# A change to a kernel

A Trainium2 kernel in Tile for eight cores. Each change is traced through the code before it is run; then its result is given, and at the end why.

## The inputs

From the reference program:

~~~python
D_MODEL = 2048
BATCH = 1
SEQ = 256
DEPTH = 1
GRID_W = 64
HEAD_DIM = 128
N_Q_HEADS = 16
N_KV_HEADS = 4
Q_BLOCK = 128
ROPE_THETA = 10000.0
ROPE_AXIS_DIM = HEAD_DIM // 2
HGRN_HEADS = D_MODEL // 128
HGRN_EXPAND = 128
HGRN_HEAD_V = D_MODEL // HGRN_HEADS
HGRN_CHUNK = 64
D_FF = 4 * D_MODEL
PLE_DIM = 256
EPS = 1e-6
ATTN_Q = N_Q_HEADS * HEAD_DIM
ATTN_KV = N_KV_HEADS * HEAD_DIM
HGRN_K = HGRN_HEADS * HGRN_EXPAND
HGRN_V = HGRN_HEADS * HGRN_HEAD_V
IN_SPLITS = (ATTN_Q, ATTN_KV, ATTN_KV, HGRN_K, HGRN_K, HGRN_K, HGRN_V, HGRN_V, D_MODEL, D_MODEL)
D_IN = ATTN_Q + 2 * ATTN_KV + 3 * HGRN_K + 2 * HGRN_V + 2 * D_MODEL
kernel_name = "hybrid_gqa_axialrope_hgrn2_bidir_gated_merge"
_drawn_inputs = setup_float32
def setup_float32(seed: int = 0) -> dict:
    key = jax.random.key(0)
    ks = jax.random.split(key, 20)
    f32 = jnp.float32
    nrm = lambda k, shape, scale: jax.random.normal(k, shape, f32) * scale
    gain = lambda k, shape: 1.0 + 0.05 * jax.random.normal(k, shape, f32)
    return {
        "x": jax.random.normal(ks[0], (BATCH, SEQ, D_MODEL), f32),
        "p": jax.random.normal(ks[1], (DEPTH, BATCH, SEQ, PLE_DIM), f32),
        "g_mix": gain(ks[2], (DEPTH, D_MODEL)),
        "w_in": nrm(ks[3], (DEPTH, D_MODEL, D_IN), D_MODEL ** -0.5),
        "g_q": gain(ks[4], (DEPTH, HEAD_DIM)),
        "g_k": gain(ks[5], (DEPTH, HEAD_DIM)),
        "w_o_attn": nrm(ks[6], (DEPTH, ATTN_Q, D_MODEL), ATTN_Q ** -0.5),
        "hgrn_lb": nrm(ks[7], (DEPTH + 1, 2, HGRN_K), 0.5),
        "g_hgrn": gain(ks[8], (DEPTH, HGRN_HEAD_V)),
        "w_o_hgrn": nrm(ks[9], (DEPTH, HGRN_V, D_MODEL), HGRN_V ** -0.5),
        "w_out": nrm(ks[10], (DEPTH, D_MODEL, D_MODEL), D_MODEL ** -0.5),
        "g_mlp": gain(ks[11], (DEPTH, D_MODEL)),
        "w_up": nrm(ks[12], (DEPTH, D_MODEL, D_FF), D_MODEL ** -0.5),
        "w_down": nrm(ks[13], (DEPTH, D_FF, D_MODEL), D_FF ** -0.5),
        "g_ple": gain(ks[14], (DEPTH, D_MODEL)),
        "w_ple_gate": nrm(ks[15], (DEPTH, D_MODEL, D_MODEL), D_MODEL ** -0.5),
        "w_ple": nrm(ks[16], (DEPTH, PLE_DIM, D_MODEL), PLE_DIM ** -0.5),
        "g_final": gain(ks[17], (D_MODEL,)),
    }
def setup_float32(seed=0):
    import zlib
    import numpy as np
    out = dict(_drawn_inputs(seed))
    spreads = {}
    factors = {'g_q': 8.0, 'g_k': 8.0, 'hgrn_lb': 3.826, 'g_hgrn': 3.318, 'g_ple': 26.018}
    for name, (base, spread) in spreads.items():
        noise = np.random.default_rng([zlib.crc32(name.encode()), seed]).standard_normal(out[name].shape)
        drawn = base * np.exp(spread * noise) if base else spread * noise
        out[name] = __import__('jax').numpy.asarray(drawn.astype(out[name].dtype))
    for name, factor in factors.items():
        out[name] = (out[name] * factor).astype(out[name].dtype)
    return out
def setup_inputs():
    return {k: jnp.asarray(v).astype(jnp.bfloat16) for k, v in setup_float32(0).items()}
~~~

## The kernel

This version passes the check below. Parts that the changes do not touch are left out, as marked.

~~~python
import numpy as np
import concourse.bass as bass
from concourse import mybir
from concourse.masks import make_identity
BF = mybir.dt.bfloat16
F32 = mybir.dt.float32
AF = mybir.ActivationFunctionType
ALU = mybir.AluOpType
AX = mybir.AxisListType
S = 256
D = 2048
KT = D // 128
EPS = 1e-6
GRID_W = 64
THETA = 10000.0
GATE_FLOOR = -10.0
SIG_FLOOR = -40.0
OFF = dict(q=0, k=2048, v=2560, qr=3072, ff=5120, fb=7168, i=9216, g=11264, ga=13312, gr=15360)
def input_shard_spec():
    a = ("core_a", "core_b", "hbm")
    return {
        "w_o_attn": (None, None, a),
# ... lines 23 to 33 left out
def rope_consts():
    t = np.arange(S)
    inv = THETA ** (-np.arange(0, 64, 2, dtype=np.float32) / 64.0)
    ar = (t // GRID_W)[:, None].astype(np.float32) * inv[None, :]
    ac = (t % GRID_W)[:, None].astype(np.float32) * inv[None, :]
    c = np.concatenate([np.cos(ar), np.cos(ac)], axis=1)
    s = np.concatenate([np.sin(ar), np.sin(ac)], axis=1)
    cs = np.stack([c, s], axis=1).reshape(2, 128, 2, 64).transpose(1, 0, 2, 3)
    return np.ascontiguousarray(cs.astype(np.float32)).reshape(128, 256)
LEVELS = (64, 32, 16, 8)
def kernel(tc, ins, outs):
    nc = tc.nc
    out = outs[0]
    G = [list(range(8))]
    c_rope = nc.inline_tensor(rope_consts(), name="c_rope")
    c_par = nc.inline_tensor(np.repeat((np.arange(8) % 2).astype(np.float32)[:, None], 128, axis=1), name="c_par")
    with (
        tc.sbuf_pool(name="const", bufs=1) as cp,
        tc.sbuf_pool(name="wts", bufs=8) as wp,
        tc.sbuf_pool(name="rem", bufs=1) as rp,
        tc.sbuf_pool(name="loc", bufs=1) as lp,
        tc.psum_pool(name="mm", bufs=6) as pp,
        tc.psum_pool(name="sm", bufs=2) as sp,
    ):
# ... lines 58 to 61 left out
        def mm_tile(name):
            return pp.tile([128, 512], F32, name=name, tag="mm")
        def sm_tile(name, shape=(128, 512), dt=F32):
            return sp.tile(list(shape), dt, name=name, tag="sm")
        E = mybir.EngineType
        ALL = {E.PE, E.Activation, E.DVE, E.Pool, E.SP}
        def tt(eng, o, a, b, op):
            eng.tensor_tensor(o, a, b, op)
        oa_all = rp.tile([128, 8, 512], BF, name="oa_all")
        oh_all = rp.tile([128, 8, 512], BF, name="oh_all")
        mx_all = [rp.tile([128, 8, 256], BF, name=f"mx_all{b}") for b in range(2)]
        x1_all = [rp.tile([128, 8, 256], BF, name=f"x1_all{b}") for b in range(2)]
        kv_all = mx_all[0]
        x2_all = x1_all
        fin_all = [rp.tile([128, 8, 256], BF, name=f"fin_all{b}") for b in range(2)]
        fs_all = [rp.tile([128, 8, 2], F32, name=f"fs_all{b}") for b in range(2)]
        u_all = [
            [t[:, :, 256 * b:256 * b + 256] for t in (oa_all, oh_all) for b in range(2)],
            [t[:] for t in mx_all + fin_all],
        ]
        ss_all = rp.tile([8, 256], F32, name="ss_all")
        ss_all2 = [rp.tile([8, 128], F32, name=f"ss_allb{b}") for b in range(2)]
        shared = [oa_all, oh_all] + mx_all + x1_all + fin_all + fs_all + [ss_all] + ss_all2
        win = ins["w_in"][0].rearrange("(k p) n -> p k n", p=128)
        with (
            tc.collective(replica_groups=G, shared_outs=[t[:] for t in shared], sems=25) as cc,
            tc.manual_schedule(engines=ALL),
        ):
            sem_i = [0]
            groups_ = {}
            def bcast(dst, src, pattern="R p f -> S p R f", key=None, last=True):
                if key not in groups_:
                    groups_[key] = (cc.sems[sem_i[0]], [], [])
                    sem_i[0] += 1
                sem, incs, dsts = groups_[key]
                incs.append(cc.remote_dma_broadcast_einops(dst, src, remote_sem=sem, repeat=pattern))
                dsts.append(dst)
                if last:
                    cc.wait_inc(sem, sum(incs), acquire=dsts)
                    del groups_[key]
            hT = wp.tile([128, KT, S], BF, name="hT", tag="w")
            nc.vector.memset(hT[:, 0, 0:1], 0.0)
            nc.scalar.preload_act_table_set("natural_log_exp_and_others")
            ident = cp.tile([128, 128], BF, name="ident")
            make_identity(nc, ident[:])
            x_sb = [lp.tile([128, D], BF, name=f"x{i}", tag="t4k", bufs=5) for i in range(2)]
# ... lines 108 to 110 left out
            xown = cp.tile([128, 2, 256], BF, name="xown")
            for i in range(2):
                nc.gpsimd.tensor_copy(xown[:, i], x_sb[i][:, bass.ds(xoff, 256)])
            mask = cp.tile([128, 6, 128], BF, name="mask")
            blk = lp.tile([128, 4, 128], BF, name="blk", tag="t1k", bufs=2)
            nc.gpsimd.memset(blk[:], 1.0)
            for n, b in enumerate(LEVELS):
                v = blk[:, n].rearrange("p (n b) -> p n b", b=b)
                nc.gpsimd.affine_select(out=v, in_=v, compare_op=ALU.is_ge, fill=0.0, base=0, pattern=[[-b, 128 // b], [0, b]], channel_multiplier=1)
                nc.gpsimd.affine_select(out=v, in_=v, compare_op=ALU.is_ge, fill=0.0, base=b - 1, pattern=[[b, 128 // b], [0, b]], channel_multiplier=-1)
            nc.gpsimd.tensor_scalar(mask[:, 0], blk[:, 0], -1.0, 1.0, ALU.mult, ALU.add)
            for n in range(1, 4):
                nc.gpsimd.tensor_tensor(mask[:, n], blk[:, n - 1], blk[:, n], ALU.subtract)
            for n, sg in ((4, 1), (5, -1)):
                nc.gpsimd.affine_select(out=mask[:, n], in_=blk[:, 3], compare_op=ALU.is_ge, fill=0.0, base=0, pattern=[[sg, 128]], channel_multiplier=-sg)
            graw = cp.tile([32, 128], BF, name="graw")
# ... lines 127 to 129 left out
            identf = cp.tile([128, 128], F32, name="identf")
            def after(d, trig):
                if trig is not None:
                    tc.add_manual_dep(
                        d.ins, trig.ins.name,
                        mybir.DependencyInfo(mybir.DependencyClass.Sync, mybir.DependencyReason.DATA), reason="load order",
                    )
            def w_cols(name, off, parts=1):
                w = wp.tile([128, KT, 256], BF, name=name, tag="w")
                n = KT // parts
                for c in range(parts):
                    nc.sync.dma_start(out=w[:, n * c:n * c + n, :], in_=win[:, n * c:n * c + n, bass.ds(pid * 256 + off, 256)])
                return w
            w_ff = w_cols("w_ff", OFF["ff"], 4)
            w_fb = w_cols("w_fb", OFF["fb"], 2)
            rope = lp.tile([128, 2, 2, 64], F32, name="rope", tag="t2k", bufs=6)
            nc.sync.dma_start(out=rope[:].rearrange("p a b c -> p (a b c)"), in_=c_rope[:, :])
            gqk = cp.tile([128, 2, 128], BF, name="gqk")
            nc.sync.dma_start(out=gqk[:, 0, :], in_=ins["g_q"][0].partition_broadcast(128))
            nc.sync.dma_start(out=gqk[:, 1, :], in_=ins["g_k"][0].partition_broadcast(128))
            par = cp.tile([128, 3], F32, name="par")
            nc.sync.dma_start(out=par[:, 0:1], in_=c_par[bass.ds(pid, 1), :].rearrange("o p -> p o"))
            w_qr = w_cols("w_qr", OFF["qr"], 2)
            w_kv = wp.tile([128, KT, 128], BF, name="w_kv", tag="w")
# ... lines 154 to 157 left out
            graw2 = cp.tile([32, 128], BF, name="graw2")
# ... lines 159 to 162 left out
            p_sb = cp.tile([128, 2, 256], BF, name="p_sb")
            nc.sync.dma_start(out=p_sb[:], in_=ins["p"][0, 0].rearrange("(i t) c -> t i c", t=128))
            wple = cp.tile([128, 2, 256], BF, name="wple")
            nc.sync.dma_start(out=wple[:], in_=ins["w_ple"][0].rearrange("(k p) n -> p k n", p=128))
            gfin = cp.tile([128, 256], BF, name="gfin")
            w_ga = wp.tile([128, KT, 256], BF, name="w_ga", tag="w")
            w_gr = wp.tile([128, KT, 256], BF, name="w_gr", tag="w")
            def load_gate(w, key, k0, k1, trig=None):
                after(nc.sync.dma_start(out=w[:, k0:k1], in_=win[:, k0:k1, bass.ds(pid * 256 + OFF[key], 256)]), trig)
            load_gate(w_ga, "ga", 0, 1)
            def w_part(name, key):
                w = wp.tile([128, KT, 256], BF, name=name, tag="w")
                v = ins[key][0].rearrange("(k p) n -> p k n", p=128)
                def load(h, trig):
                    after(nc.sync.dma_start(out=w[:, 8 * h:8 * h + 8], in_=v[:, 8 * h:8 * h + 8, :]), trig)
                return w, load
            def w_full(name, key, trig=None, parts=2):
                w = wp.tile([128, KT, 256], BF, name=name, tag="w")
                n = KT // parts
                v = ins[key][0].rearrange("(k p) n -> p k n", p=128)
                for c in range(parts):
                    after(nc.sync.dma_start(out=w[:, n * c:n * c + n, :], in_=v[:, n * c:n * c + n, :]), trig)
                return w
            w_up, w_dn = [], []
            def load_up_k(w, c, k0, k1, trig):
                after(nc.sync.dma_start(out=w[:, k0:k1], in_=ins["w_up"][0].rearrange("(k p) n -> p k n", p=128)[:, k0:k1, 256 * c:256 * c + 256]), trig)
            def load_up_half(w, c, h, trig):
                after(nc.sync.dma_start(out=w[:, 8 * h:8 * h + 8], in_=ins["w_up"][0].rearrange("(k p) n -> p k n", p=128)[:, 8 * h:8 * h + 8, 256 * c:256 * c + 256]), trig)
            def load_dn(c, trig=None):
                w = wp.tile([128, 2, 8, 256], BF, name=f"w_dn{c}", tag="w")
                v = ins["w_down"][0].rearrange("(r c h p) n -> p c h r n", r=8, c=4, h=2)
                for h in range(2):
                    after(nc.sync.dma_start(out=w[:, h], in_=v[:, c, h]), trig)
                w_dn.append(w)
            gT = cp.tile([128, 32], F32, name="gT")
            tps = []
            groups = ((0, 4), (4, 4), (8, 4), (12, 2), (14, 2))
            for k0, nk in groups:
                tp = pp.tile([128, 4, 256], BF, name="tp", tag="mm")
                tps.append(tp)
                for j in range(nk):
                    nc.tensor.transpose(tp[:, j, 0:128], x_sb[0][:, 128 * (k0 + j):128 * (k0 + j) + 128], ident[:])
            gps = sm_tile("gps", (128, 1024), BF)
            nc.tensor.transpose(gps[:, 0:32], graw[:], ident[0:32, 0:32])
            nc.vector.tensor_copy(gT[:], gps[:, 0:32])
            nc.vector.tensor_copy(identf[:], ident[:])
            onesc = cp.tile([128, 1], BF, name="onesc")
            nc.vector.memset(onesc[:], 1.0)
            ones8 = cp.tile([8, 128], F32, name="ones8")
            nc.vector.memset(ones8[:], 1.0)
            onesf = lp.tile([128, 128], F32, name="onesf", tag="sq", bufs=2)
            nc.vector.memset(onesf[:], 1.0)
            ones16 = cp.tile([128, 16], F32, name="ones16")
            nc.vector.memset(ones16[:], 1.0)
            mhalf = cp.tile([128, 1], F32, name="mhalf")
            nc.vector.memset(mhalf[:], -0.5)
            mean8 = cp.tile([8, 1], F32, name="mean8")
            nc.vector.memset(mean8[:], 1.0 / D)
            epsc = cp.tile([128, 1], F32, name="epsc")
            nc.vector.memset(epsc[:], EPS)
            C = lp.tile([128, 2, 2, S + 4], F32, name="C")
            nc.vector.memset(C[:, :, :, 0:1], 0.0)
            def rsqrt_mean(dst, ss, n):
                nc.scalar.activation(dst, ss, AF.Ln, scale=1.0 / n, bias=epsc[0:dst.shape[0], :])
                nc.scalar.activation(dst, dst, AF.Exp, scale=-0.5)
            st = cp.tile([128, 4, 2], F32, name="st")
            junk = lp.tile([128, D], BF, name="junk", tag="t4k", bufs=5)
            nc.scalar.activation(junk[:], x_sb[0][:], AF.Square, accum_out=st[:, 0, 0:1])
            for n, (k0, nk) in enumerate(groups):
                tp = tps[n]
                for j in range(nk):
                    nc.tensor.transpose(tp[:, j, 128:256], x_sb[1][:, 128 * (k0 + j):128 * (k0 + j) + 128], ident[:])
                for j in range(nk):
                    k = k0 + j
                    if n in (1, 4):
                        nc.scalar.activation(hT[:, k, :], tp[:, j, :], AF.Copy, scale=gT[:, k:k + 1])
                    else:
                        nc.vector.tensor_scalar(hT[:, k, :], tp[:, j, :], gT[:, k:k + 1], None, ALU.mult)
            junk = lp.tile([128, D], BF, name="junk", tag="t4k", bufs=5)
            nc.scalar.activation(junk[:, 0:1024], x_sb[1][:, 0:1024], AF.Square, accum_out=st[:, 0, 1:2])
            nc.vector.scalar_tensor_tensor(
                junk[:, 1024:2048], x_sb[1][:, 1024:2048], 1.0, x_sb[1][:, 1024:2048], ALU.mult, ALU.mult, accum_out=st[:, 3, 0:1],
            )
            nc.vector.tensor_tensor(st[:, 0, 1:2], st[:, 0, 1:2], st[:, 3, 0:1], ALU.add)
            rsqrt_mean(st[:, 1], st[:, 0], D)
            rs, rs2, lnrs = st[:, 1], st[:, 2], st[:, 3]
            nc.scalar.activation(lnrs, rs, AF.Ln)
            diag = lp.tile([128, 2, 128], F32, name="diag", tag="t1k", bufs=2)
# ... lines 251 to 254 left out
            lbw = cp.tile([128, 4, 4], F32, name="lbw")
# ... lines 256 to 259 left out
            nc.scalar.activation(ltmp, ltmp, AF.Ln, bias=1.0)
            nc.scalar.activation(lb, ltmp, AF.Exp, scale=-1.0)
            nc.vector.tensor_scalar(omlb, lb, -1.0, 1.0, ALU.mult, ALU.add)
            nc.vector.tensor_scalar(nomlb, lb, 1.0, None, ALU.subtract)
            def proj_T(ps, w, j):
                for k in range(KT):
                    nc.tensor.matmul(
                        ps[:, 256 * j:256 * j + 256], lhsT=w[:, k, 128 * j:128 * j + 128], rhs=hT[:, k, :],
                        start=(k == 0), stop=(k == KT - 1),
                    )
            def proj_t(ps, o_, w, i, ks=range(KT)):
                for k in ks:
                    nc.tensor.matmul(
                        ps[:, o_:o_ + 256], lhsT=hT[:, k, 128 * i:128 * i + 128], rhs=w[:, k, :],
                        start=(k == 0), stop=(k == KT - 1),
                    )
            def sig_chain(t):
                nc.scalar.activation(t, t, AF.Exp, scale=-1.0)
                nc.scalar.activation(t, t, AF.Ln, bias=1.0)
                nc.scalar.activation(t, t, AF.Exp, scale=-1.0)
            ropeg = cp.tile([128, 2, 2, 2, 128], F32, name="ropeg")
            gneg = cp.tile([128, 2, 128], BF, name="gneg")
            nc.gpsimd.tensor_scalar(gneg[:], gqk[:], -1.0, None, ALU.mult)
            def halves(ap):
                return ap.rearrange("p (a h c) -> p a h c", a=2, h=2)
# ... lines 285 to 291 left out
            rsB = cp.tile([128, S], F32, name="rsB")
            rsB2 = rsB[:].unsqueeze(1).to_broadcast([128, 2, S])
            ef = lp.tile([128, 2, 2, S], F32, name="ef", tag="t4k", bufs=5)
            l1 = lp.tile([128, 2, 2, S], F32, name="l1", tag="t4k", bufs=5)
            l2 = lp.tile([128, 2, 2, S], F32, name="l2", tag="t4k", bufs=5)
            kk = lp.tile([128, 2, 2, S], BF, name="kk")
            psf = [mm_tile("ps_f") for d in range(2)]
            proj_T(psf[0], w_ff, 0)
            proj_T(psf[0], w_ff, 1)
            pr_ = sm_tile("ps_rs")
            for i in range(2):
                nc.tensor.matmul(pr_[:, 128 * i:128 * i + 128], lhsT=onesf[:], rhs=diag[:, i], start=True, stop=True)
            proj_T(psf[1], w_fb, 0)
            proj_T(psf[1], w_fb, 1)
            ps_kv = [mm_tile(f"ps_kv{i}") for i in range(2)]
            nc.vector.tensor_copy(rsB[:], pr_[:, 0:S])
            qn = lp.tile([128, 2, 3, 128], F32, name="qn", tag="t3k", bufs=2)
            qb = lp.tile([128, 2, 3, 128], F32, name="qb", tag="t3k", bufs=2)
            qsq = lp.tile([128, 128], F32, name="qsq")
            qst = lp.tile([128, 2, 3, 2], F32, name="qst")
            qkn = lp.tile([128, 2, 2, 128], BF, name="qkn")
            ps_q = [mm_tile(f"ps_q{i}") for i in range(2)]
            kvb = lp.tile([128, 2, 128], BF, name="kvb")
            kvl = lp.tile([128, 2, 2, 128], BF, name="kvl")
            def rope_sq(i, n):
                ps, c0 = (ps_q[i], 128 * n) if n < 2 else (ps_kv[i], 0)
                nc.scalar.activation(qsq[:], ps[:, c0:c0 + 128], AF.Square, accum_out=qst[:, i, n, 0:1])
            def rope_rs(i, ns):
                sl = slice(ns[0], ns[-1] + 1)
                nc.scalar.activation(qst[:, i, sl, 1], qst[:, i, sl, 0], AF.Ln, scale=rs2[:, i:i + 1], bias=epsc[:])
                nc.scalar.activation(qst[:, i, sl, 1], qst[:, i, sl, 1], AF.Exp, scale=-0.5, bias=lnrs[:, i:i + 1])
            def rope_part(i, n):
                ps, c0 = (ps_q[i], 128 * n) if n < 2 else (ps_kv[i], 0)
                nc.vector.tensor_tensor(qn[:, i, n], ps[:, c0:c0 + 128], ropeg[:, i, n // 2, 0], ALU.mult)
                for hf in range(2):
                    o_ = qb[:, i, n].rearrange("p (a h c) -> p a h c", a=2, h=2)[:, :, hf]
                    x_ = ps[:, c0:c0 + 128].rearrange("p (a h c) -> p a h c", a=2, h=2)[:, :, 1 - hf]
                    s_ = ropeg[:, i, n // 2, 1].rearrange("p (a h c) -> p a h c", a=2, h=2)[:, :, hf]
                    nc.vector.tensor_tensor(o_, x_, s_, ALU.mult)
            def kv_part(i):
                rope_sq(i, 2)
                nc.scalar.activation(qst[:, i, 2, 1:2], qst[:, i, 2, 0:1], AF.Ln, scale=rs2[:, i:i + 1], bias=epsc[:])
                nc.scalar.activation(qst[:, i, 2, 1:2], qst[:, i, 2, 1:2], AF.Exp, scale=par[:, 2:3], bias=lnrs[:, i:i + 1])
                return nc.vector.tensor_scalar(kvb[:, i], qn[:, i, 2], qst[:, i, 2, 1:2], None, ALU.mult)
            def mask_kv():
                nc.vector.tensor_scalar(par[:, 1:2], par[:, 0:1], -1.0, 1.0, ALU.mult, ALU.add)
                nc.vector.tensor_scalar(par[:, 2:3], par[:, 1:2], -0.5, None, ALU.mult)
                nc.vector.tensor_scalar(ropeg[:, :, 1, 0], ropeg[:, :, 1, 0], par[:, 1:2], par[:, 0:1], ALU.mult, ALU.add)
                nc.vector.tensor_scalar(ropeg[:, :, 1, 1], ropeg[:, :, 1, 1], par[:, 1:2], None, ALU.mult)
            def scan(d):
                for h in range(2):
                    nc.vector.tensor_tensor_scan(C[:, d, h, 1:S + 1], l2[:, d, h], l1[:, d, h], 0.0, ALU.add, ALU.subtract)
            for d in range(2):
                nc.vector.tensor_tensor(ef[:, d], psf[d][:].rearrange("p (h t) -> p h t", h=2), rsB2, ALU.mult)
# ... lines 346 to 348 left out
                else:
                    scan(0)
                nc.scalar.activation(ef[:, d], ef[:, d], AF.Exp, scale=-1.0)
                nc.scalar.activation(l1[:, d], ef[:, d], AF.Ln, bias=1.0)
                for h in range(2):
                    nc.scalar.activation(l2[:, d, h], ef[:, d, h], AF.Ln, bias=1.0, scale=lb[:, 2 * d + h:2 * d + h + 1])
            qt, kt_, larg = {}, {}, {}
            def lev_args(eng, b, ds=(0, 1)):
                npair = S // (2 * b)
                if b not in larg:
                    larg[b] = lp.tile([128, 2, 2, S], F32, name="lev_a", tag="t4k", bufs=5)
                arg = larg[b]
                for d in ds:
                    for h in range(2):
                        def half(shift, f):
                            v = C[:, d, h, shift:shift + S].rearrange("p (n f b) -> p n f b", f=2, b=b)
                            return v[:, :, f]
                        ref = C[:, d, h, 0:S].rearrange("p (n f b) -> p n f b", f=2, b=b)[:, :, 1, 0:1].to_broadcast([128, npair, b])
                        def dst(qk, f):
                            return arg[:, qk, h].rearrange("p (n f b) -> p n f b", f=2, b=b)[:, :, f]
                        if d == 0:
                            tt(eng, dst(0, 1), half(1, 1), ref, ALU.subtract)
                            tt(eng, dst(1, 0), ref, half(1, 0), ALU.subtract)
                        else:
                            tt(eng, dst(0, 0), ref, half(0, 0), ALU.subtract)
                            tt(eng, dst(1, 1), half(0, 1), ref, ALU.subtract)
            def lev_exp(b):
                e = lp.tile([128, 2, 2, S], BF, name="lev_e", tag="t2k", bufs=6)
                nc.scalar.activation(e[:], larg[b][:], AF.Exp)
                return e
            def lev_mult(b, e, eng=nc.vector):
                qt[b] = lp.tile([128, 2, S], BF, name=f"qt{b}", tag="q1k", bufs=10)
                kt_[b] = lp.tile([128, 2, S], BF, name=f"kt{b}", tag="q1k", bufs=10)
                eng.tensor_tensor(qt[b][:], qq[:], e[:, 0], ALU.mult)
                for h in range(2):
                    for f in range(2):
                        v = lambda ap: ap.rearrange("p (n f b) -> p n f b", f=2, b=b)[:, :, f]
                        eng.tensor_tensor(v(kt_[b][:, h]), v(kk[:, f, h]), v(e[:, 1, h]), ALU.mult)
            def leaf_args(eng):
                lf = lp.tile([128, 2, 2, S], F32, name="lf", tag="t4k", bufs=5)
# ... lines 389 to 403 left out
            lev_args(nc.gpsimd, 64, (1,))
            nc.scalar.activation(ef[:], l1[:], AF.Exp, scale=-1.0)
            ps = mm_tile("ps_qr")
            proj_T(ps, w_qr, 0)
# ... lines 408 to 414 left out
            qx = lp.tile([128, 2, S], F32, name="qx", tag="t2k", bufs=6)
            qe = lp.tile([128, 2, S], F32, name="qe", tag="t2k", bufs=6)
# ... lines 417 to 419 left out
            for d in range(2):
                for h in range(2):
                    j = 2 * d + h
                    nc.vector.tensor_scalar(kk[:, d, h], ef[:, d, h], nomlb[:, j:j + 1], omlb[:, j:j + 1], ALU.mult, ALU.add)
            for i in range(2):
                rope_part(i, 2)
                nc.vector.tensor_tensor(qn[:, i, 2], qn[:, i, 2], qb[:, i, 2], ALU.add)
            for i in range(2):
                g_kv = kv_part(i)
            bcast(kv_all[:], kvb[:].rearrange("p i d -> p (i d)"))
            load_gate(w_ga, "ga", 1, 16, g_kv)
            load_gate(w_gr, "gr", 0, 16, g_kv)
# ... lines 432 to 435 left out
            for i in range(2):
# ... lines 437 to 442 left out
                if i == 0:
                    qq = lp.tile([128, 2, S], BF, name="qq")
                    nc.vector.tensor_tensor(qq[:], qx[:], qe[:], ALU.mult)
                    lep = lp.tile([128, 2, 2, S], BF, name="lev_e", tag="t2k", bufs=6)
                    nc.scalar.activation(lep[:], lf[:], AF.Exp)
                    lem = lp.tile([128, 2, 2, S], BF, name="lev_e", tag="t2k", bufs=6)
                    nc.scalar.activation(lem[:], lf[:], AF.Exp, scale=-1.0)
            lq = lp.tile([128, 2, 2, S], BF, name="lq", tag="t2k", bufs=6)
            lk = lp.tile([128, 2, 2, S], BF, name="lk", tag="t2k", bufs=6)
# ... lines 452 to 461 left out
            vv = lp.tile([128, 2, 256], BF, name="vv")
            gx = lp.tile([128, 2, 256], F32, name="gx")
            ge = lp.tile([128, 2, 256], F32, name="ge", tag="t4k", bufs=5)
# ... lines 465 to 469 left out
            qkT = lp.tile([128, 3, S], BF, name="qkT")
            tp = sm_tile("tpq", (128, 1024), BF)
            for n in range(3):
                for i in range(2):
# ... lines 474 to 478 left out
            for i in range(2):
                nc.scalar.activation(vv[:, i], ps_i[i][:, 0:256], AF.Copy, scale=rs[:, i:i + 1])
            lev_mult(32, e32, nc.gpsimd)
            proj_t(ps_g[1], 0, w_g, 1, range(0, 8))
# ... lines 483 to 485 left out
            pr = lp.tile([128, 2, 2, S], BF, name="pr", tag="t2k", bufs=6)
            mxs = lp.tile([128, 2, 2, 2], F32, name="mxs")
            for h in range(2):
                ps = mm_tile("ps_s")
                for i in range(2):
                    nc.tensor.matmul(ps[:, 256 * i:256 * i + 256], lhsT=qkT[:, h, 128 * i:128 * i + 128], rhs=qkT[:, 2, :], start=True, stop=True)
                nc.vector.tensor_reduce(mxs[:, h, 0], ps[:].rearrange("p (i k) -> p i k", i=2), axis=AX.X, op=ALU.max, negate=False)
                nc.vector.tensor_tensor(mxs[:, h, 0], mxs[:, h, 0], qst[:, :, h, 1], ALU.mult)
                for i in range(2):
                    nc.scalar.activation(
                        pr[:, h, i], ps[:, 256 * i:256 * i + 256], AF.Exp, bias=mxs[:, h, 0, i:i + 1], scale=qst[:, i, h, 0:1],
                        accum_out=mxs[:, h, 1, i:i + 1],
                    )
            proj_t(ps_g[1], 0, w_g, 1, range(8, 16))
            def gx_evac(i):
                nc.vector.tensor_scalar(gx[:, i], ps_g[i][:, 0:256], rs[:, i:i + 1], None, ALU.mult)
                nc.vector.tensor_scalar(ge[:, i], gx[:, i], SIG_FLOOR, None, ALU.max)
# ... lines 503 to 508 left out
            gT2 = cp.tile([128, 32], F32, name="gT2")
            gps = sm_tile("gps2", (128, 1024), BF)
            nc.tensor.transpose(gps[:, 0:32], graw2[:], ident[0:32, 0:32])
            nc.vector.tensor_copy(gT2[:], gps[:, 0:32])
            sig_chain(ge[:])
            nc.gpsimd.tensor_tensor(gx[:], gx[:], ge[:], ALU.mult)
            gs = lp.tile([128, 2, 2, S], F32, name="gs")
            def gate_evac(n, j, src):
                nc.vector.tensor_tensor(gs[:, n, j], src, rsB[:], ALU.mult)
                nc.vector.tensor_scalar(gs[:, n, j], gs[:, n, j], SIG_FLOOR, None, ALU.max)
            ps_ga = [mm_tile(f"ps_ga{j}") for j in range(2)]
            ps_gr = [mm_tile(f"ps_gr{j}") for j in range(2)]
            def proj_gate(ps, w, j, ks=range(KT)):
                for k in ks:
                    nc.tensor.matmul(ps[j][:, 0:256], lhsT=w[:, k, 128 * j:128 * j + 128], rhs=hT[:, k, :], start=(k == 0), stop=(k == KT - 1))
            proj_gate(ps_ga, w_ga, 0)
            cross = lp.tile([128, 2, 2, 128], BF, name="cross", tag="t1k", bufs=2)
            ps = mm_tile("ps_x")
            for h in range(2):
                for i in range(2):
                    nc.tensor.matmul(
                        ps[:, 256 * h + 128 * i:256 * h + 128 * i + 128],
                        lhsT=kt_[128][:, h, 128 * (1 - i):128 * (1 - i) + 128], rhs=qt[128][:, h, 128 * i:128 * i + 128],
                        start=True, stop=True,
                    )
            nc.scalar.activation(cross[:].rearrange("p h i t -> p (h i t)"), ps[:], AF.Copy)
            proj_gate(ps_ga, w_ga, 1, range(0, 8))
            lev_mult(8, e8)
            scm = [lp.tile([128, 2, 6, 128], BF, name=f"scm{i}", tag="t3k", bufs=2) for i in range(2)]
            def scores(i):
                sl = slice(128 * i, 128 * i + 128)
                for h in range(2):
                    ps = mm_tile("ps_l")
                    for n, b in enumerate(LEVELS):
                        nc.tensor.matmul(ps[:, 128 * n:128 * n + 128], lhsT=kt_[b][:, h, sl], rhs=qt[b][:, h, sl], start=True, stop=True)
                    nc.vector.tensor_tensor(scm[i][:, h, 0:4].rearrange("p n t -> p (n t)"), ps[:], mask[:, 0:4].rearrange("p n t -> p (n t)"), ALU.mult)
                ps = mm_tile("ps_lf")
                for h in range(2):
                    for d in range(2):
                        nc.tensor.matmul(ps[:, 256 * h + 128 * d:256 * h + 128 * d + 128], lhsT=lk[:, d, h, sl], rhs=lq[:, d, h, sl], start=True, stop=True)
                nc.vector.tensor_tensor(
                    scm[i][:, :, 4:6], ps[:].rearrange("p (h n t) -> p h n t", h=2, n=2),
                    mask[:, 4:6].unsqueeze(1).to_broadcast([128, 2, 2, 128]), ALU.mult,
                )
            prT = lp.tile([128, 2, 2, S], BF, name="prT")
            o_at = cp.tile([128, 2, S], BF, name="o_at")
            for h in range(2):
                tp = sm_tile("tpp", (128, 1024), BF)
                for kt in range(2):
                    for i in range(2):
# ... lines 559 to 567 left out
            w_oh = w_full("w_oh", "w_o_hgrn")
            bcast(oa_all[:], o_at[:].rearrange("p h t -> p (h t)"))
            w_ot = w_part("w_ot", "w_out")
            w_ot[1](0, g_oa)
# ... lines 572 to 575 left out
            on = lp.tile([128, 2, 2, 128], BF, name="on", tag="t1k", bufs=2)
            ost = lp.tile([128, 2, 2, 2], F32, name="ost")
            o_hg = cp.tile([128, 2, 2, 128], BF, name="o_hg")
            ps_o = []
            def on_tile(i):
                for h in range(2):
                    nc.vector.scalar_tensor_tensor(
                        on[:, i, h], ps_o[i][:, 128 * h:128 * h + 128], ost[:, i, h, 1:2], gx[:, i, 128 * h:128 * h + 128], ALU.mult, ALU.mult,
                    )
            def o_tile(i):
                ps = mm_tile("ps_o")
                for h in range(2):
                    o_ = ps[:, 128 * h:128 * h + 128]
                    nc.tensor.matmul(o_, lhsT=cross[:, h, i], rhs=vv[:, 1 - i, 128 * h:128 * h + 128], start=True, stop=False)
                    for n in range(6):
                        nc.tensor.matmul(o_, lhsT=scm[i][:, h, n], rhs=vv[:, i, 128 * h:128 * h + 128], start=False, stop=(n == 5))
                for h in range(2):
                    nc.scalar.activation(qsq[:], ps[:, 128 * h:128 * h + 128], AF.Square, accum_out=ost[:, i, h, 0:1])
                rsqrt_mean(ost[:, i, :, 1], ost[:, i, :, 0], 128)
                ps_o.append(ps)
            def oh_send(i):
                tp = sm_tile("tpo", (128, 1024), BF)
                for h in range(2):
                    nc.tensor.transpose(tp[:, 128 * h:128 * h + 128], on[:, i, h], ident[:])
                g = nc.vector.tensor_scalar(o_hg[:, i].rearrange("p h t -> p (h t)"), tp[:, 0:256], gT2[:, 4:5], None, ALU.mult)
                bcast(oh_all[:, :, 256 * i:256 * i + 256], o_hg[:, i].rearrange("p h t -> p (h t)"))
                return g
            o_tile(0)
# ... lines 604 to 614 left out
            def y_proj(ps, c0, w, rhs, j):
                for k in range(KT):
                    r, hh = divmod(k, 2)
                    nc.tensor.matmul(
                        ps[:, c0:c0 + 128], lhsT=w[:, k, 128 * j:128 * j + 128], rhs=rhs(r, hh),
                        start=(k == 0), stop=(k == KT - 1),
                    )
            def ya_proj(b, j):
                y_proj(ya[b], 128 * j, w_oa, lambda r, hh: oa_all[:, r, 256 * hh + 128 * b:256 * hh + 128 * b + 128], j)
            ya_proj(0, 0)
            g_oh = oh_send(1)
            w_up.append(wp.tile([128, KT, 256], BF, name="w_up0", tag="w"))
            w_up.append(wp.tile([128, KT, 256], BF, name="w_up1", tag="w"))
# ... lines 628 to 634 left out
            x1 = [lp.tile([128, 2, 128], F32, name=f"x1_{b}", tag="q1k", bufs=10) for b in range(2)]
            x1g = [cp.tile([128, 2, 128], BF, name=f"x1g{b}") for b in range(2)]
            mixd = [cp.tile([128, 2, 128], BF, name=f"mixd{b}") for b in range(2)]
            for b in range(2):
# ... lines 639 to 642 left out
                ma = lp.tile([128, 2, 128], F32, name="ma", tag="t2k", bufs=6)
                nc.vector.tensor_tensor(ma[:], ya[b][:, 0:256].rearrange("p (j t) -> p j t", j=2), gs[:, 0, :, tb], ALU.mult)
                for j in range(2):
                    yh = mm_tile("ps_yh")
                    y_proj(yh, 0, w_oh, lambda r, hh: oh_all[:, r, 256 * b + 128 * hh:256 * b + 128 * hh + 128], j)
                    mb = lp.tile([128, 128], F32, name="mb", tag="t2k", bufs=6)
                    nc.vector.tensor_tensor(mb[:], yh[:, 0:128], gs[:, 1, j, tb], ALU.mult)
                    g_mx = nc.vector.tensor_tensor(mixd[b][:, j], mb[:], ma[:, j], ALU.add)
                bcast(mx_all[b][:], mixd[b][:].rearrange("p j t -> p (j t)"))
                for k0, k1 in (((2, 8), (8, 15)), ((15, 16),))[b]:
                    load_up_k(w_up[1], 1, k0, k1, g_mx)
            w_up.append(wp.tile([128, KT, 256], BF, name="w_up2", tag="w"))
            load_up_k(w_up[2], 2, 0, 3, g_mx)
            tpe = sm_tile("tpe", (128, 1024), BF)
            for k in range(2):
                for i in range(2):
                    nc.tensor.transpose(tpe[:, 256 * k + 128 * i:256 * k + 128 * i + 128], p_sb[:, i, 128 * k:128 * k + 128], ident[:])
            pT = cp.tile([128, 2, S], BF, name="pT")
            pw = cp.tile([128, 2, 256], F32, name="pw")
            nc.vector.tensor_copy(pT[:].rearrange("p k t -> p (k t)"), tpe[:, 0:512])
            ssl = cp.tile([1, 256], F32, name="ssl", tag="sslm")
            ssl2 = [cp.tile([1, 128], F32, name=f"sslb{b}", tag="ssl", bufs=2) for b in range(2)]
            sq = {}
            def sumsq_sq(key, src):
                sq[key] = lp.tile([128, 2, 128], BF, name="sq", tag="sq", bufs=2)
                nc.scalar.activation(sq[key][:], src, AF.Square)
            def sumsq_send(key, loc, dst):
                pq = sm_tile("pq")
                for j in range(2):
                    nc.tensor.matmul(pq[0:1, 0:128], lhsT=onesc[:], rhs=sq[key][:, j], start=(j == 0), stop=(j == 1))
                nc.vector.tensor_copy(loc[:], pq[0:1, 0:128])
                bcast(dst[:], loc[:], "R p f -> S (R p) f")
            def sumsq_recv(dst, src, power):
                pq = sm_tile("pq2")
                nc.tensor.matmul(pq[:, 0:256], lhsT=ones8[:], rhs=src[:], start=True, stop=True)
                nc.scalar.activation(dst, pq[:, 0:256], AF.Ln, scale=1.0 / D, bias=epsc[:])
                nc.scalar.activation(dst, dst, AF.Exp, scale=power)
            ps_pw = mm_tile("ps_pw")
            for b in range(2):
                for j in range(2):
                    ps = mm_tile("ps_x1")
                    o_ = ps[:, 0:128]
                    nc.tensor.matmul(o_, lhsT=xown[:, b, 128 * j:128 * j + 128], rhs=ident[:], start=True, stop=False)
                    for k in range(KT):
                        r, hh = divmod(k, 2)
                        nc.tensor.matmul(o_, lhsT=w_ot[0][:, k, 128 * j:128 * j + 128], rhs=mx_all[b][:, r, 128 * hh:128 * hh + 128], start=False, stop=(k == KT - 1))
                    g_x1 = nc.vector.tensor_scalar(x1g[b][:, j], o_, gT2[:, j:j + 1], None, ALU.mult)
                    nc.scalar.activation(x1[b][:, j], o_, AF.Copy)
                bcast(x1_all[b][:], x1g[b][:].rearrange("p j t -> p (j t)"))
                if b == 0:
                    load_up_k(w_up[2], 2, 3, 9, g_x1)
                    load_up_k(w_up[2], 2, 9, 16, g_x1)
                    w_up.append(wp.tile([128, KT, 256], BF, name="w_up3", tag="w"))
                    load_up_half(w_up[3], 3, 0, g_x1)
                    load_up_half(w_up[3], 3, 1, g_x1)
                sumsq_sq(b, x1[b][:])
                if b == 0:
                    for i in range(2):
# ... lines 701 to 704 left out
            r2 = lp.tile([128, 256], F32, name="r2", tag="q1k", bufs=10)
            x2 = [cp.tile([128, 2, 128], BF, name=f"x2_{b}") for b in range(2)]
            x1h = [lp.tile([128, 2, 128], F32, name=f"x1h{b}", tag="q1k", bufs=10) for b in range(2)]
            x2g = [cp.tile([128, 2, 128], BF, name=f"x2g{b}") for b in range(2)]
            fs = [cp.tile([128, 256], BF, name=f"fs{b}") for b in range(2)]
            fss = [cp.tile([128, 2], F32, name=f"fss{b}") for b in range(2)]
            r3 = [cp.tile([128, 1], F32, name=f"r3{b}") for b in range(2)]
            def up(b, hook, loads):
                u = lp.tile([128, 8, 128], BF, name="u", tag="t2k", bufs=6)
                for c2 in range(4):
# ... lines 715 to 724 left out
                    ur = lp.tile([128, 256], F32, name="ur", tag="t1k", bufs=2)
                    nc.scalar.activation(ur[:], ps[:, 0:256], AF.Relu)
                    g_u = nc.vector.tensor_tensor(u[:, 2 * c2:2 * c2 + 2].rearrange("p c t -> p (c t)"), ps[:, 0:256], ur[:], ALU.mult)
                    bcast(u_all[b][c2], u[:, 2 * c2:2 * c2 + 2].rearrange("p c t -> p (c t)"), key=("u", b, max(c2, 1 - b)), last=(b == 1 or c2 > 0))
                    if c2 in loads:
                        load_dn(loads[c2], g_u)
            def x1_half(b):
                for j in range(2):
                    nc.vector.tensor_scalar(x1h[b][:, j], x1[b][:, j], gT2[:, 2 + j:3 + j], None, ALU.mult)
            tx, wg = {}, []
            def x2_send(b, ps, js):
                for j in js:
                    tx[b, j] = lp.tile([128, 128], F32, name="tx", tag="tx", bufs=2)
                    g_d = nc.vector.tensor_tensor(tx[b, j][:], ps[j][:, 0:128], r2[:, 128 * b:128 * b + 128], ALU.mult)
                    nc.vector.scalar_tensor_tensor(x2g[b][:, j], tx[b, j][:], gT2[:, 2 + j:3 + j], x1h[b][:, j], ALU.mult, ALU.add)
                lo, hi = 128 * js[0], 128 * js[-1] + 128
                if b == 0:
                    wg[0][1](1, g_d)
                    after(nc.sync.dma_start(out=gfin[:], in_=ins["g_final"][:].partition_broadcast(128)), g_d)
                bcast(x2_all[b][:, :, lo:hi], x2g[b][:].rearrange("p j t -> p (j t)")[:, lo:hi])
            def x2_keep(b):
                for j in range(2):
                    nc.vector.tensor_tensor(x2[b][:, j], tx[b, j][:], x1[b][:, j], ALU.add)
            def r3_recv(b):
                pq = sm_tile("pq3")
                nc.tensor.matmul(pq[:, 0:1], lhsT=ss_all2[b][:], rhs=mean8[:], start=True, stop=True)
                nc.vector.tensor_scalar(r3[b][:], pq[:, 0:1], EPS, None, ALU.add)
                nc.gpsimd.tensor_tensor(r3[b][:], r3[b][:], mhalf[:], ALU.pow)
            def x2_tok(b):
                ps = mm_tile("ps_x2t")
                for j in range(2):
                    nc.tensor.matmul(ps[:, 128 * j:128 * j + 128], lhsT=x2[b][:, j], rhs=ident[:], start=True, stop=True)
                return ps
            r4 = [lp.tile([128, 2], F32, name=f"r4{b}") for b in range(2)]
            def r4_recv(b):
                fj = lp.tile([128, 16], F32, name="fj", tag="fj", bufs=2)
                nc.vector.scalar_tensor_tensor(
                    fj[:], fs_all[b][:].rearrange("p r n -> p (r n)"), EPS / 16, ones16[:], ALU.add, ALU.mult, accum_out=r4[b][:, 0:1],
                )
                nc.gpsimd.tensor_tensor(r4[b][:, 1:2], r4[b][:, 0:1], mhalf[:], ALU.pow)
            def final(b, parts):
                ot = lp.tile([128, 8, 256], BF, name="ot", tag="t4k", bufs=5)
                n = 8 // parts
                for c in range(parts):
                    sl = slice(n * c, n * c + n)
                    nc.vector.tensor_scalar(ot[:, sl], fin_all[b][:, sl], r4[b][:, 1:2], None, ALU.mult)
                    q = nc.scalar if c % 2 else nc.sync
                    q.dma_start(out=out[0, 128 * b:128 * b + 128, 256 * n * c:256 * n * c + 256 * n], in_=ot[:, sl].rearrange("p r f -> p (r f)"))
            def send_ss():
                pq = sm_tile("pq")
                for b in range(2):
                    for j in range(2):
                        nc.tensor.matmul(pq[0:1, 128 * b:128 * b + 128], lhsT=onesc[:], rhs=sq[b][:, j], start=(j == 0), stop=(j == 1))
                nc.vector.tensor_copy(ssl[:], pq[0:1, 0:256])
                bcast(ss_all[:], ssl[:], "R p f -> S (R p) f")
            up(0, send_ss, {0: 1, 1: 2})
            x1_half(0)
# ... lines 782 to 784 left out
            nc.scalar.preload_act_table_set("sigmoid_and_others")
            def dn_mm(ps, b, c, js):
                for h in range(2):
                    for r in range(8):
                        for j in js:
                            g = nc.tensor.matmul(
                                ps[j][:, 0:128], lhsT=w_dn[c][:, h, r, 128 * j:128 * j + 128],
                                rhs=u_all[b][c][:, r, 128 * h:128 * h + 128],
                                start=(c == 0 and h == 0 and r == 0), stop=(c == 3 and h == 1 and r == 7),
                            )
                return g
            ps_d = [[mm_tile(f"ps_d{b}") for j in range(2)] for b in range(2)]
            for c in range(3):
                dn_mm(ps_d[0], 0, c, (0, 1))
            g_dn = dn_mm(ps_d[1], 1, 0, (0, 1))
            wg.append(w_part("w_pg", "w_ple_gate"))
            wg[0][1](0, g_dn)
            dn_mm(ps_d[0], 0, 3, (0, 1))
            x2_send(0, ps_d[0], (0, 1))
            x2_keep(0)
            sumsq_sq(2, x2[0][:])
            for c in range(1, 3):
                dn_mm(ps_d[1], 1, c, (0, 1))
            sumsq_send(2, ssl2[0], ss_all2[0])
            xt0 = x2_tok(0)
            for j in range(2):
                dn_mm(ps_d[1], 1, 3, (j,))
                x2_send(1, ps_d[1], (j,))
            x2_keep(1)
            sumsq_sq(3, x2[1][:])
            z = [lp.tile([128, 256], F32, name="z", tag="t1k", bufs=2) for b in range(2)]
            halves_ = [slice(128 * c, 128 * c + 128) for c in range(2)]
            whole = slice(0, 256)
            def z_sig(b, c):
                nc.scalar.activation(z[b][:, c], ps_z[b][c.start // 128][:, 0:128], AF.Sigmoid, scale=r3[b][:])
            def z_mul(b, c):
                nc.vector.tensor_tensor(z[b][:, c], z[b][:, c], pw[:, b, c], ALU.mult)
            def z_add(b, xt, c):
                nc.vector.tensor_tensor(z[b][:, c], z[b][:, c], xt[:, c], ALU.add)
            def z_gain(b, c):
                nc.vector.tensor_tensor(fs[b][:, c], z[b][:, c], gfin[:, c], ALU.mult)
            def z_sq(b, c, n):
                fq = lp.tile([128, 256], BF, name="fq", tag="sq", bufs=2)
                nc.scalar.activation(fq[:, c], z[b][:, c], AF.Square, scale=float(D) ** -0.5, accum_out=fss[b][:, n:n + 1])
            def z_mm(ps, b, order, c, first, last):
                for n, (r, hh) in enumerate(order):
                    nc.tensor.matmul(
                        ps[c][:, 0:128], lhsT=x2_all[b][:, r, 128 * hh:128 * hh + 128], rhs=wg[0][0][:, 2 * r + hh, halves_[c]],
                        start=(first and n == 0), stop=(last and n == len(order) - 1),
                    )
            lo = [(r, hh) for r in range(4) for hh in range(2)]
            hi = [(r, hh) for r in range(4, 8) for hh in range(2)]
            ps_z = [[mm_tile(f"ps_z0{c}") for c in range(2)]]
            for c in range(2):
                z_mm(ps_z[0], 0, lo, c, True, False)
            r3_recv(0)
            z_mm(ps_z[0], 0, hi, 0, False, True)
            sumsq_send(3, ssl2[1], ss_all2[1])
            z_mm(ps_z[0], 0, hi, 1, False, True)
            for c in range(2):
                z_sig(0, halves_[c])
            ps_z.append([mm_tile(f"ps_z1{c}") for c in range(2)])
            for c in range(2):
                z_mm(ps_z[1], 1, [(r, 0) for r in range(8)], c, True, False)
            xt1 = x2_tok(1)
            for c in range(2):
                z_mul(0, halves_[c])
                z_add(0, xt0, halves_[c])
                z_sq(0, halves_[c], c)
            bcast(fs_all[0][:], fss[0][:])
            z_gain(0, whole)
            bcast(fin_all[0][:], fs[0][:])
            r3_recv(1)
            for c in range(2):
                z_mm(ps_z[1], 1, [(r, 1) for r in range(8)], c, False, True)
            r4_recv(0)
            for c in range(2):
                z_sig(1, halves_[c])
            z_mul(1, halves_[0])
            z_add(1, xt1, halves_[0])
            z_mul(1, halves_[1])
            z_gain(1, halves_[0])
            bcast(fin_all[1][:, :, halves_[0]], fs[1][:, halves_[0]], key="f1", last=False)
            z_sq(1, halves_[0], 0)
            z_add(1, xt1, halves_[1])
            z_sq(1, halves_[1], 1)
            z_gain(1, halves_[1])
            bcast(fs_all[1][:], fss[1][:])
            bcast(fin_all[1][:, :, halves_[1]], fs[1][:, halves_[1]], key="f1")
            final(0, 2)
            r4_recv(1)
            final(1, 4)
~~~

## The check

Each version is built for the chip and then run in the instruction-level simulator with its race detector on. The run must end, and the outputs must be finite and agree with the reference within bounds. A version can fail by a data race, a semaphore race, a deadlock, NaN or inf, wrong values, a read of memory that it has not written, or a refusal by the build. The simulator fills memory that was never written with NaN and refuses most reads of bytes that still belong to an earlier tile. Tile gives a tile its slot at its first write; tiles of one tag take their slots in the order in which the code first writes them, while other ready work may be reordered; a deadlock over slots is found when the kernel is built. The race detector takes semaphore waits and drains, with what follows from them, as order. Queue order serves between TensorE's matmuls and transposes, except in the row-tile case below; on another engine it does not order a compute instruction's write after an earlier compute instruction's read, whatever the distance. It also counts as data races, when nothing orders them, two engines on one PSUM bank and 32-partition quadrant, reads included; two matmuls from different row tiles of one tiling mode into one bank and quadrant; and two Pool instructions in which different Q7 cores both read or both write the same 16 partitions, the cores being counted from each operand's start partition. A wait on an engine's compute instruction covers its earlier compute instructions. Most reads of SBUF or PSUM bytes last written under another tensor's name are refused, padding included.

## Change 1, to the kernel above

~~~diff
--- before.py
+++ after.py
@@ -80,7 +80,7 @@
             [t[:] for t in mx_all + fin_all],
         ]
         ss_all = rp.tile([8, 256], F32, name="ss_all")
-        ss_all2 = [rp.tile([8, 128], F32, name=f"ss_allb{b}") for b in range(2)]
+        ss_all2 = [rp.tile([128, 8, 1], F32, name=f"ss_allb{b}") for b in range(2)]
         shared = [oa_all, oh_all] + mx_all + x1_all + fin_all + fs_all + [ss_all] + ss_all2
         win = ins["w_in"][0].rearrange("(k p) n -> p k n", p=128)
         with (
@@ -216,8 +216,6 @@
             nc.vector.memset(ones16[:], 1.0)
             mhalf = cp.tile([128, 1], F32, name="mhalf")
             nc.vector.memset(mhalf[:], -0.5)
-            mean8 = cp.tile([8, 1], F32, name="mean8")
-            nc.vector.memset(mean8[:], 1.0 / D)
             epsc = cp.tile([128, 1], F32, name="epsc")
             nc.vector.memset(epsc[:], EPS)
             C = lp.tile([128, 2, 2, S + 4], F32, name="C")
@@ -661,17 +659,11 @@
             pw = cp.tile([128, 2, 256], F32, name="pw")
             nc.vector.tensor_copy(pT[:].rearrange("p k t -> p (k t)"), tpe[:, 0:512])
             ssl = cp.tile([1, 256], F32, name="ssl", tag="sslm")
-            ssl2 = [cp.tile([1, 128], F32, name=f"sslb{b}", tag="ssl", bufs=2) for b in range(2)]
+            ssl2 = [cp.tile([128, 1], F32, name=f"sslb{b}") for b in range(2)]
             sq = {}
             def sumsq_sq(key, src):
                 sq[key] = lp.tile([128, 2, 128], BF, name="sq", tag="sq", bufs=2)
                 nc.scalar.activation(sq[key][:], src, AF.Square)
-            def sumsq_send(key, loc, dst):
-                pq = sm_tile("pq")
-                for j in range(2):
-                    nc.tensor.matmul(pq[0:1, 0:128], lhsT=onesc[:], rhs=sq[key][:, j], start=(j == 0), stop=(j == 1))
-                nc.vector.tensor_copy(loc[:], pq[0:1, 0:128])
-                bcast(dst[:], loc[:], "R p f -> S (R p) f")
             def sumsq_recv(dst, src, power):
                 pq = sm_tile("pq2")
                 nc.tensor.matmul(pq[:, 0:256], lhsT=ones8[:], rhs=src[:], start=True, stop=True)
@@ -746,14 +738,18 @@
                 for j in range(2):
                     nc.vector.tensor_tensor(x2[b][:, j], tx[b, j][:], x1[b][:, j], ALU.add)
             def r3_recv(b):
-                pq = sm_tile("pq3")
-                nc.tensor.matmul(pq[:, 0:1], lhsT=ss_all2[b][:], rhs=mean8[:], start=True, stop=True)
-                nc.vector.tensor_scalar(r3[b][:], pq[:, 0:1], EPS, None, ALU.add)
+                fj = lp.tile([128, 16], F32, name="fj", tag="fj", bufs=2)
+                nc.vector.scalar_tensor_tensor(
+                    fj[:, 0:8], ss_all2[b][:].rearrange("p r n -> p (r n)"), EPS / 8, ones16[:, 0:8], ALU.add, ALU.mult, accum_out=r3[b][:],
+                )
                 nc.gpsimd.tensor_tensor(r3[b][:], r3[b][:], mhalf[:], ALU.pow)
             def x2_tok(b):
                 ps = mm_tile("ps_x2t")
                 for j in range(2):
                     nc.tensor.matmul(ps[:, 128 * j:128 * j + 128], lhsT=x2[b][:, j], rhs=ident[:], start=True, stop=True)
+                xq = lp.tile([128, 256], BF, name="xq", tag="sq", bufs=2)
+                nc.scalar.activation(xq[:], ps[:, 0:256], AF.Square, scale=float(D) ** -0.5, accum_out=ssl2[b][:])
+                bcast(ss_all2[b][:], ssl2[b][:])
                 return ps
             r4 = [lp.tile([128, 2], F32, name=f"r4{b}") for b in range(2)]
             def r4_recv(b):
@@ -802,16 +798,13 @@
             dn_mm(ps_d[0], 0, 3, (0, 1))
             x2_send(0, ps_d[0], (0, 1))
             x2_keep(0)
-            sumsq_sq(2, x2[0][:])
-            for c in range(1, 3):
-                dn_mm(ps_d[1], 1, c, (0, 1))
-            sumsq_send(2, ssl2[0], ss_all2[0])
+            dn_mm(ps_d[1], 1, 1, (0, 1))
             xt0 = x2_tok(0)
+            dn_mm(ps_d[1], 1, 2, (0, 1))
             for j in range(2):
                 dn_mm(ps_d[1], 1, 3, (j,))
                 x2_send(1, ps_d[1], (j,))
             x2_keep(1)
-            sumsq_sq(3, x2[1][:])
             z = [lp.tile([128, 256], F32, name="z", tag="t1k", bufs=2) for b in range(2)]
             halves_ = [slice(128 * c, 128 * c + 128) for c in range(2)]
             whole = slice(0, 256)
@@ -839,14 +832,13 @@
                 z_mm(ps_z[0], 0, lo, c, True, False)
             r3_recv(0)
             z_mm(ps_z[0], 0, hi, 0, False, True)
-            sumsq_send(3, ssl2[1], ss_all2[1])
+            xt1 = x2_tok(1)
             z_mm(ps_z[0], 0, hi, 1, False, True)
             for c in range(2):
                 z_sig(0, halves_[c])
             ps_z.append([mm_tile(f"ps_z1{c}") for c in range(2)])
             for c in range(2):
                 z_mm(ps_z[1], 1, [(r, 0) for r in range(8)], c, True, False)
-            xt1 = x2_tok(1)
             for c in range(2):
                 z_mul(0, halves_[c])
                 z_add(0, xt0, halves_[c])
~~~

### Trace

1. The diff, hunk by hunk.
 - a: `ss_all2` changes from `[8, 128]` F32 to `[128, 8, 1]` F32 in `rp`; it stays in `shared`.
 - b: `mean8` and its memset go.
 - c: `ssl2` changes from `[1, 128]` with tag `ssl` to `[128, 1]` untagged in `cp`. `sumsq_send` goes, and with it two `sm` tiles and two PSUM copies.
 - d: `r3_recv` drops its `sm` tile and matmul for a VectorE `scalar_tensor_tensor` with accumulator into `r3[b]`, scratch in tag `fj`.
 - e: `x2_tok` gains a ScalarE Square of its `mm` tile into scratch `xq` (tag `sq`), accumulator into `ssl2[b]`, and a broadcast.
 - f: the calls of `sumsq_sq` and `sumsq_send` for keys 2 and 3 go; `x2_tok(0)` moves between `dn_mm` c=1 and c=2 of `ps_d[1]`.
 - g: `x2_tok(1)` moves ahead of the last `hi` matmuls of `ps_z[0]` and of both `ps_z1` tiles.

2. Shapes of the broadcast. `bcast(ss_all2[b][:], ssl2[b][:])` uses the default pattern `"R p f -> S p R f"`. With R=8, p=128, f=1 the destination is `[128, 8, 1]`: core r's value for partition p lands at `[p, r, 0]`. `fs_all` `[128, 8, 2]` from `fss` `[128, 2]` has the same form with f=2. Each run is 4 bytes instead of 8. The Trainium skill makes runs under 512 B slow, not wrong. The partition is dim 0 on both sides, as it must be.

3. Semaphore count. Is one of the 25 used too often? Two broadcasts on key `None` are removed (`sumsq_send` 2 and 3) and two are added (`x2_tok` 0 and 1). Each opens and closes its group in one call since `last=True`. The open group `"f1"` starts later and has its own key. In code order the sequence is x2(0), ss(0), x2(1) j=0, x2(1) j=1, ss(1), as before. The total and the assignment of indices are unchanged.

4. Values. `x2[b]` is `[feature, j, token]`. The matmul with `lhsT=x2[b][:, j]` and `rhs=ident` gives `ps[token, 128*j + feature]`. So `ps[:, 0:256]` holds this core's 256 features per token.
 - `AF.Square` with `scale=D**-0.5` and accumulation gives sum(x²)/2048 per token.
 - `r3_recv` sums `(ss + EPS/8) * 1` over 8 columns: the mean square over 8·256 = 2048 features plus EPS. The old path computed sum·(1/D), then `+ EPS`.
 - `r3[b]` was already one value per token partition, because the matmul of `[8, 128]` by `[8, 1]` gave `[128, 1]`. `z_sig` uses it unchanged as `scale`.
 The PSUM copy of bf16 `x2` through a one-nonzero matmul is exact, and the squares are no longer rounded to bf16 before the sum. The quantity is the same.

5. Does the accumulator add onto NaN left in unwritten `ssl2`? `z_sq` writes `accum_out=fss[b][:, n:n + 1]` into an fss never initialised either, and its result feeds the output, so the form overwrites. For VectorE, `r4_recv` does the same into `r4[b][:, 0:1]`. `ssl2[b]` is therefore written before the broadcast reads it.

6. Operand legality. The ScalarE source is PSUM, with 256 fp32 in one 2 KiB bank; the outputs are SBUF. The VectorE inputs are `ss_all2` viewed as `[128, 8]` and `ones16[:, 0:8]`, both starting at partition 0, so the different-quadrant hazard does not arise. `ones16` is set to 1.0 near the start. GpSimd's `pow` touches only SBUF, `r3` and `mhalf`. The accumulators are fp32 while `xq` is bf16, as `fq` is in `z_sq`. Square already ran after `preload_act_table_set("sigmoid_and_others")`, in the removed `sumsq_sq(2, ...)` and in `z_sq`.

7. Two engines on one bank. ScalarE now reads the `ps_x2t` bank, and VectorE later reads it in `z_add`. Can both be there at once? The accesses are to one tile, where Tile orders any two engines on a bank. There is also a data chain for b=0: Square(xt0) → `ssl2[0]` → broadcast → wait → `r3_recv(0)` → `z_sig(0)` → `z_mul(0)` → `z_add(0, xt0)`. Own-core data is included, since R runs over all 8 cores. The chain for b=1 is identical with `r3_recv(1)`. Both reads are ordered.

8. `mm` slots, 6 of them. First-write order at the end: `ps_d` ×4, x2t0, z00, z01, x2t1, z10, z11.
 - At x2t0: four `ps_d` plus x2t0 make 5. `ps_d[0]` is released by `x2_send(0)`.
 - At z00 and z01: at most 4 + 1 + 2 = 7 in the sequence, but both `ps_d[0]` slots are free by then.
 - At x2t1: it needs `x2_keep(1)`, which follows both `x2_send(1)` reads on VectorE, so `ps_d[1]` has been read.
 - At z10 and z11: live are x2t0, z00, z01, x2t1, z10, z11 = 6.
 Neither z10 nor z11 needs z00's release. It is the same set of six as before, with x2t1 now first written ahead of z10 and z11.

9. Hang through program order under `manual_schedule`? TensorE runs dn(1,1), x2_tok(0), dn(1,2). Its wait is on `x2_keep(0)`, which VectorE reaches after `x2_send(0)`; that needs dn(0,3), earlier on TensorE, and `r2`. ScalarE meets Square(xt0), then Square(xt1), then `z_sig(0)`. Square(xt1) needs x2_tok(1), which needs `x2_keep(1)`, ahead of `r3_recv(0)` on VectorE. So a VectorE wait for remote `ss_all2[0]` cannot hold xt1 back. `ss_all2[0]` needs only Square(xt0) on every core. On TensorE, x2_tok(1) comes after `hi` c=0, which needs remote `x2_all[0]`, sent before. `r3_recv(1)` needs `ss_all2[1]`, sent after Square(xt1), earlier on each core. No cycle appears.

10. Tag `sq`, bufs=2. The order is ... sq[0], sq[1], xq(0), xq(1), fq×4. `sq[0]` and `sq[1]` are last read by `send_ss`, inside `up(0, ...)`, long before xq(0). Nothing reads xq or fq, so each slot is released by its own writer. All are 512 bytes. Tag `fj`: the order is r3(0), r3(1), r4(0), r4(1), matching code order; only columns 0:8 are written in the first two and none is read.

11. Names and waits removed. `mean8` appeared only in the old `r3_recv`. `sumsq_send` is printed only at keys 2 and 3; lines 701-704, 715-724 and 782-784 are left out, and `send_ss` does the first sum itself with `onesc`. Removed with the blocks are TensorE's wait for `ss_all2` and VectorE's waits for `pq` and `pq3`. The wait for the remote data now belongs to VectorE's read, the form `fs_all` has in `r4_recv`. The destination stays in `dsts`, so the acquire covers it.

12. Lifetime of `ssl2` and `ss_all2`. Each `ssl2[b]` is written once and read by one broadcast. Each `ss_all2[b]` is written only by remote DMA and overlays no other buffer: `u_all` uses `oa_all`, `oh_all`, `mx_all` and `fin_all` only. Per partition, `ss_all2` and `ssl2` need fewer bytes, so space shrinks.

13. Interleaved accumulation. Between `hi` c=0 and `hi` c=1 the x2t1 matmuls with `start=True` run while `ps_z[0][1]` is open. They clear bits only in their own bank, and z01 is a separate tile, so its partial sum keeps its bits.

14. Weighing. No fault was found. The riskiest new access is VectorE's read of `ss_all2[b]`, filled by 4-byte remote writes; `cc.wait_inc(sem, sum(incs), acquire=dsts)` closes it, as it does for `fs_all`. Some doubt remains over the f=1 pattern in the broadcast builder and over the left-out lines. The forecast is a pass.

Verdict before the run: it passes the check (chance of passing: 88 in 100).

### Result

The version failed with a data race.

~~~text
concourse.bass_interp.WorkerRaceCondition: Worker process crashed during simulation: 2 (exit code 1), 3 (exit code 1), 4 (exit code 1), 6 (exit code 1), 7 (exit code 1), 8 (exit code 1)
Worker 2 raised bass_rust.RaceCondition: Multi-core race on fin_all0_124: prior op issued by core 1, current op issued by core 4 (detected on core 1)
WRITE(fin_all0_124) without proper synchronization with prior op READ(fin_all0_124) which is core 1 PE instruction #2147, but this WRITE is only synchronized with core 1 PE instructions through #2127.
Prior Instruction I-1880 :  PE Matmult out=[dt.float32@ps_d1_1657_set:[[512, 128], [1, 128]]] in=[dt.bfloat16@fin_all0_124_set+1024:[[2048, 128], [1, 128]], dt.bfloat16@w_dn2_1410_set+1152:[[4096, 128], [1, 128]]] start_tensor_calc=False stop_tensor_calc=False tile_size=(128, 128) tile_position=(0, 0) ldweights=False  layer=timed_kernel
Current Instruction I-2024 :  PL RemoteDMABroadcastHostgenTriggerAnt wait:S[DVE_88]>=185 out=[dt.bfloat16@fin_all0_124_set:[[2048, 128], [1, 2048]]] in=[dt.bfloat16@fs0_1315_set:[[256, 128], [1, 256]]] contiguous_bytes=512 remote_sem=123 remote_sem_name=collective_22_88 local_sem_update=SyncUpdate(sync_type='semaphore', id=126, ant_name='DMAHOSTGEN0_88', update_mode='sem-add-imm', update_value=16, update_reg=None) src_stride_d=0 src_stride_i=262144 src_stride_j=0 dst_stride_s=512 dst_stride_i=262144 dst_stride_j=0 dim_i=128 dim_j=1 dst_shared=False cce=0 cce_dtype=0 replica_group_size=8 port_p [cut]
Prior Instruction Traceback:
File "kernel.py", line 803, in kernel
dn_mm(ps_d[1], 1, 2, (0, 1))
File "kernel.py", line 786, in dn_mm
g = nc.tensor.matmul(
Current Instruction Traceback:
File "kernel.py", line 848, in kernel
bcast(fin
~~~

## Trying a fix

Core 4's `bcast(fin_all[0][:], fs[0][:])` (I-2024) writes core 1's `fin_all0`, while core 1's PE read #2147, `dn_mm(ps_d[1], 1, 2, (0, 1))`, is unordered; the order reaches only #2127. `u_all[1][2]` is `fin_all[0]`. Core 4's send follows its `r3_recv(0)`, which waits for every core's `ss_all2[0]`. That count vouches for core 1's TensorE only up to `x2_tok(0)`, which the change put before `dn_mm` c=2; the old `sumsq_send(2, ...)` stood after it. The repair must make `ss_all2[0]` leave after that read. Moving `x2_tok(0)` behind c=2 does so without an extra wait and keeps the new statistic. The twin, `fin_all[1]` read at c=3, is covered: `x2_tok(1)` follows both c=3 calls.

~~~diff
--- before.py
+++ after.py
@@ -799,7 +799,7 @@
             x2_send(0, ps_d[0], (0, 1))
             x2_keep(0)
-            dn_mm(ps_d[1], 1, 1, (0, 1))
+            for c in range(1, 3):
+                dn_mm(ps_d[1], 1, c, (0, 1))
             xt0 = x2_tok(0)
-            dn_mm(ps_d[1], 1, 2, (0, 1))
             for j in range(2):
                 dn_mm(ps_d[1], 1, 3, (j,))
~~~

Square(xt0) waits for TensorE matmuls that now follow the last read of `fin_all[0]`, so each core's `ss_all2[0]` arrival vouches for that read before any core sends `fin_all[0]`. Tile counts, slots and semaphore order stay as they were, and the position matches the original `x2_tok(0)`. What remains is a fault hidden behind this race, in the final broadcasts or the shared `fj` scratch; none shows in the printed lines, so a pass is likely. Chance of passing: 90 in 100.

The patched version passed the check.

The run confirms that the new order closes the race; the patched version was not run on a chip. The patch cures the fault and keeps the new statistic. It gives up the early `x2_tok(0)`, whose Square and message now come after `dn_mm` c=2. The text before the run says that `ss_all2[0]` must leave after that read, which is too strict: any other message that leaves each core after the read, and that every sender waits for before it sends `fin_all[0]`, would order the write as well. Another place, untested: run c=2 before `x2_tok(0)` and c=1 after it, since c=1 reads `mx_all[1]`, which no later printed line overwrites.

## Why change 1 failed

A core may overwrite a peer's buffer only when its write is ordered after the peer's last read, by a message, or a chain of messages, that left the peer after that read. `cc.wait_inc` alone holds no engine; here the wait comes with the read of `ss_all2[0]` in `r3_recv(0)`. Before the change, the copy from `pq` waited on a matmul behind that read, and its broadcast carried the order. Nothing was run on a chip, but the order is missing there too, and the page "Trainium Architecture — The Big Picture" of the Trainium skill calls unsynchronised access to one memory a real hazard.

The trace in hindsight. Step 12 stopped short. It recorded that "`u_all` uses `oa_all`, `oh_all`, `mx_all` and `fin_all` only" but used this only to clear `ss_all2`. It never asked what holds back the peers' later write to a buffer that `dn_mm` reads.

Step 9 saw "dn(1,1), x2_tok(0), dn(1,2)" and tested it for hangs alone. Step 11 listed the removed waits by engine and missed what the old `pq` wait carried across cores. Step 7 had even written down the chain from Square(xt0) to `z_mul(0)`; continued to `bcast(fin_all[0][:], ...)`, it shows the gap.

All these lines are printed. Step 14's "No fault was found" falls with this. The shapes in step 2 and the values in step 4 hold.

To carry over. When a change moves or replaces a cross-core message, list the reads that its old place on the sender vouched for, aliases such as `u_all` included. For each buffer that peers later overwrite, check that its last read still comes before that message leaves, or before another message that the overwriting core waits for, as `ss_all2[1]` serves for `fin_all[1]`.
